# A change to a kernel

A Trainium2 kernel in raw Bass for eight cores. Each change is traced through the code before it is run; then its result is given, and at the end why.

## The inputs

From the reference program:

~~~python
D_MODEL = 1024
BATCH = 2
SEQ = 16384
DEPTH = 1
N_MEM = 256
D_FF = 2816
D_CONV = D_MODEL
CONV_WIDTH = 31
D_SGU = D_MODEL
SGU_GROUPS = 4
CHUNK = 128
X_HEADS = 4
X_HEAD_DIM = D_MODEL // X_HEADS
D_IN = 2 * D_CONV + 2 * D_SGU + 2 * D_MODEL
EPS_RMS = 1e-6
EPS_LN = 1e-5
def setup_inputs(seed: int = 0) -> dict:
    key = jax.random.key(seed)
    ks = jax.random.split(key, 32)
    def dense(k, shape, fan_in):
        return jax.random.normal(k, shape, jnp.float32) * (fan_in ** -0.5)
    def gain(k, shape):
        return 1.0 + 0.02 * jax.random.normal(k, shape, jnp.float32)
    def small(k, shape):
        return 0.02 * jax.random.normal(k, shape, jnp.float32)
    L = DEPTH
    return {
        "x": jax.random.normal(ks[0], (BATCH, SEQ, D_MODEL), jnp.float32),
        "mem": jax.random.normal(ks[1], (BATCH, N_MEM, D_MODEL), jnp.float32),
        "ffn1_norm": gain(ks[2], (L, D_MODEL)),
        "ffn1_w_gu": dense(ks[3], (L, D_MODEL, 2 * D_FF), D_MODEL),
        "ffn1_w_down": dense(ks[4], (L, D_FF, D_MODEL), D_FF),
        "mix_norm": gain(ks[5], (L, D_MODEL)),
        "w_in": dense(ks[6], (L, D_MODEL, D_IN), D_MODEL),
        "b_in": small(ks[7], (L, D_IN)),
        "conv_w": dense(ks[8], (L, CONV_WIDTH, D_CONV), CONV_WIDTH),
        "conv_b": small(ks[9], (L, D_CONV)),
        "conv_ln_g": gain(ks[10], (L, D_CONV)),
        "conv_ln_b": small(ks[11], (L, D_CONV)),
        "w_a_out": dense(ks[12], (L, D_CONV, D_MODEL), D_CONV),
        "sgu_ln_g": gain(ks[13], (L, D_SGU)),
        "sgu_ln_b": small(ks[14], (L, D_SGU)),
        "sgu_w": dense(ks[15], (L, SGU_GROUPS, CHUNK, CHUNK), CHUNK),
        "sgu_b": gain(ks[16], (L, SGU_GROUPS, CHUNK)),
        "w_b_out": dense(ks[17], (L, D_SGU, D_MODEL), D_SGU),
        "w_out": dense(ks[18], (L, D_MODEL, D_MODEL), D_MODEL),
        "xattn_norm": gain(ks[19], (L, D_MODEL)),
        "mem_norm": gain(ks[20], (L, D_MODEL)),
        "w_q": dense(ks[21], (L, D_MODEL, D_MODEL), D_MODEL),
        "w_kv": dense(ks[22], (L, D_MODEL, 2 * D_MODEL), D_MODEL),
        "w_o": dense(ks[23], (L, D_MODEL, D_MODEL), D_MODEL),
        "ffn2_norm": gain(ks[24], (L, D_MODEL)),
        "ffn2_w_gu": dense(ks[25], (L, D_MODEL, 2 * D_FF), D_MODEL),
        "ffn2_w_down": dense(ks[26], (L, D_FF, D_MODEL), D_FF),
        "final_norm": gain(ks[27], (D_MODEL,)),
    }
~~~

## The kernel

This version passes the check below. Parts that the changes do not touch are left out, as marked.

~~~python
import contextlib
import numpy as np
import concourse.bass as bass
import concourse.mybir as mybir
from concourse.bass_utils import run_bass_kernel_spmd
F32 = mybir.dt.float32
BF16 = mybir.dt.bfloat16
AF = mybir.ActivationFunctionType
ALU = mybir.AluOpType
AX = mybir.AxisListType
P = 128
D = 1024
DC = 8
DFF = 2816
FC = 22
TT = 512
NMEM = 256
HALO = 32
NCORES = 8
SEQ = 16384
SLOT_ELEMS = 4096
NSLOT = 7
EPS_RMS = 1e-6
EPS_LN = 1e-5
V_G_FFN1, V_G_MIX, V_G_XAT, V_G_MEM, V_G_FFN2, V_G_FIN = 0, 8, 16, 24, 32, 40
V_BIN = 48
V_CONVB, V_CLNG, V_CLNB = 96, 104, 112
V_SLNG = 120
V_SLNB = V_SLNG + 8
V_HMASK = V_SLNB + 8
NV = V_HMASK + 1
NBANK = 6
NSQ = 6
POOL_FROM = 2
NTF = 4
NST = 3
STW = TT + HALO
def gate_up(tag):
    return [("gu", "gu" + tag, jj) for jj in range(11)]
def down(tag):
    return [("down", "dn" + tag, c) for c in range(DC)]
class Count:
    def __init__(self):
        self.n = {}
    def up(self, name, by=1):
        self.n[name] = self.n.get(name, 0) + by
        return self.n[name]
    def at(self, name):
        return self.n.get(name, 0)
class Tables:
    def __init__(self, NT):
        self.plan, self.done_at = [], []
        self.bank, self.tf, self.sq, self.rs, self.conv = [], [], [], [], []
        self.padd = []
        self.n = Count()
        self.norm(("xn_rdy", self.n.up("xn_rdy", DC)))
        for i in range(4):
            self.stage([("cols", "wkv", i)], "kv_rdy", 4)
        self.each("wst_rdy", 1)
        self.each("b2_rdy", 1)
        for i in range(2):
            self.stage([("cols", "wq", i)], "mk_rdy", 8)
        self.halo_norm("xh1_rdy")
        self.norm(("xn1_rdy", self.n.up("xn1_rdy", DC)))
        self.norm(("xn_rdy", self.n.up("xn_rdy", DC)))
        for i in range(2):
            self.stage([("cols", "wo", i)], "mk_rdy", 8)
        self.begin = []
        for it in range(NT):
            self.begin.append(len(self.plan))
            if it == 0:
                self.ffn_pair()
            elif it > 1:
                self.ffn("1")
            if it != 1:
                self.norm(None, it >= POOL_FROM)
                here = len(self.rs) - 1
            if it == 0:
                self.halo_norm("xh2_rdy")
            self.glu(halo=it == 0)
            self.rs[here] = ("at_rdy", self.n.at("at_rdy"))
            self.mixer(it)
            self.norm(None)
            self.attention()
            self.norm(None, it >= POOL_FROM)
            here = len(self.rs) - 1
            if 0 < it < NT - 1:
                self.norm(("xn1_rdy", self.n.up("xn1_rdy", DC)), it >= POOL_FROM)
            self.ffn("2", raw=True)
            self.rs[here] = ("h_rdy", self.n.at("h_rdy"))
            if it == 0:
                self.norm(None)
                here = len(self.rs) - 1
            self.norm(("y_rdy", self.n.up("y_rdy", DC)), it >= POOL_FROM)
        self.begin += 2 * [len(self.plan)]
        self.loads = []
        loads = Count()
        for w in range(len(self.plan)):
            self.loads.append(loads.up((w % NSLOT, self.cast(w))))
    def cast(self, w):
        if self.plan[w][0] == "mem":
            return False
        return w < self.begin[1] or w < self.begin[2] and self.late(w)
    def late(self, w):
        return self.plan[w][1] not in ("gu1", "dn1") and self.plan[w][2] % 2 == 1
    def stored(self, w):
        return self.cast(w) and w >= self.begin[0] and (w >= self.begin[1] or not self.late(w))
    def each(self, name, count, by=1):
        self.bank += [(name, self.n.up(name, by)) for _ in range(count)]
    def take(self, names):
        self.plan += names
        self.done_at += [None for _ in names]
    def give(self, count):
        for _ in range(count):
            self.done_at[self.done_at.index(None)] = len(self.bank)
    def stage(self, names, rdy, count):
        self.take(names)
        self.each(rdy, count)
        self.give(len(names))
    def norm(self, last, by_pool=False):
        if by_pool:
            self.padd.append((len(self.sq), self.n.at("padd")))
        for c in range(DC - 1):
            if by_pool:
                self.sq.append(("padd", self.n.up("padd") if c else self.n.at("padd") + 1))
            else:
                self.sq.append(("sq_free", self.n.up("sq_free")))
        if by_pool:
            self.n.up("padd")
        self.sq.append(("ns_full", self.n.up("ns_full")))
        self.n.up("sq_full", DC)
        self.rs.append(last)
    def halo_norm(self, rdy):
        self.sq.append(("ns_full", self.n.up("ns_full")))
        self.n.up("sq_full")
        self.rs.append((rdy, self.n.up(rdy, DC)))
    def gate(self, rdy, raw):
        full = self.n.up("tf_full")
        self.bank.append(("graw", self.n.up("graw")) if raw else ("tf_full", full))
        self.bank.append((rdy, self.n.up(rdy)))
        self.tf.append(self.bank[-1])
    def ffn(self, tag, raw=False):
        for name in gate_up(tag):
            self.take([name])
            for _ in range(2):
                self.gate("hid_rdy", raw)
            self.give(1)
        for name in down(tag):
            self.stage([name], "h_rdy", 1)
    def ffn_pair(self):
        for name in gate_up("1"):
            self.take([name])
            for _ in range(2):
                self.gate("hid_rdy", False)
            self.each("hh_rdy", 1)
            for _ in range(2):
                self.gate("hid1_rdy", False)
            self.give(1)
        for name in down("1"):
            self.take([name])
            self.each("h_rdy", 1)
            self.each("hd_rdy", 1)
            self.each("h1_rdy", 1)
            self.give(1)
    def glu(self, halo):
        for p in range(2):
            self.take([("cols", "win", p), ("cols", "win", 2 + p)])
            for _ in range(4):
                self.gate("at_rdy", True)
            if halo:
                self.each("halo_rdy", 1)
            self.give(2)
    def mixer(self, it):
        for p in range(2):
            self.stage([("cols", "win", 6 + p)], "vb_rdy", 4)
        by_pool = it >= POOL_FROM
        if by_pool:
            base = self.n.at("padd")
            self.padd.append((len(self.sq), base))
            self.n.up("padd", 2 * DC - 2)
        for p in range(2):
            self.take([("cols", "cv", p), ("cols", "win", 4 + p)])
            for c in range(4 * p, 4 * p + 4):
                last = c == DC - 1
                if by_pool and not last:
                    self.sq += [("padd", base + 2 * max(c, 1) - 1), ("padd", base + 2 * max(c, 1))]
                else:
                    self.sq.append(("sq_free", self.n.up("sq_free")))
                    self.sq.append(("stat_full", it + 1) if last else ("sq_free", self.n.up("sq_free")))
                self.each("sq_full", 1, 2)
                self.conv.append(len(self.bank))
                self.each("u_rdy", 1)
            self.give(2)
        for p in range(2):
            self.take([("cols", "win", 10 + p)])
            for _ in range(4):
                self.each("gb_rdy", 1)
                self.each("sp_rdy", 1)
            self.give(1)
        for p in range(2):
            self.stage([("cols", "wb", p)], "t2_rdy", 4)
        for p in range(2):
            self.take([("cols", "win", 8 + p), ("cols", "wa", p)])
            for _ in range(4):
                self.gate("mg_rdy", raw=False)
            self.give(2)
        for p in range(2):
            self.stage([("cols", "wout", p)], "h_rdy", 4)
    def attention(self):
        self.take([("mem", "mk", 0), ("mem", "mk", 1), ("mem", "vw", 0), ("mem", "vw", 1)])
        self.each("e_rdy", 6, 2)
        self.each("pt_rdy", 1)
        self.each("e_rdy", 1, 2)
        self.each("pt_rdy", 1)
        self.each("e_rdy", 1, 2)
        self.give(2)
        self.each("ha_rdy", 6)
        self.each("pt_rdy", 2)
        self.each("ha_rdy", 2)
        for p in range(2):
            self.each("h_rdy", 4)
            self.give(1)
def build_program(NT):
    nc = bass.Bass("TRN2", target_bir_lowering=False)
    es = contextlib.ExitStack()
    def dram_in(name, shape, dt=F32):
        return nc.dram_tensor(name, list(shape), dt, kind="ExternalInput").ap()
# ... lines 228 to 247 left out
    y_d = nc.dram_tensor("y", [NT, P, DC, TT], F32, kind="ExternalOutput").ap()
    tables = Tables(NT)
    plan, done_at = tables.plan, tables.done_at
    sids = {}
    for desc in plan[tables.begin[0]:]:
        sids.setdefault(desc, len(sids))
    scratch = nc.dram_tensor("wscratch", [len(sids), P, SLOT_ELEMS], BF16, kind="Internal").ap()
    h1dram = nc.dram_tensor("h1scratch", [P, DC, TT], F32, kind="Internal").ap()
    adram = nc.dram_tensor("ascratch", [DC, P, HALO + TT], BF16, kind="Internal")
    def sb(name, shape, dt):
        return es.enter_context(nc.sbuf_tensor("sb_" + name, list(shape), dt))
    def sem(name):
        return es.enter_context(nc.semaphore(name))
# ... lines 261 to 294 left out
    psum = [es.enter_context(nc.psum_tensor("ps%d" % i, [P, TT], F32)) for i in range(8)]
# ... lines 296 to 311 left out
    KT = hid[:, 16:20, :].rearrange("p a (b n) -> p (a b) n", n=NMEM)
    VT = hid[:, 20:24, :].rearrange("p a (b n) -> p (a b) n", n=NMEM)
    vws = [vtok[:, :, :].rearrange("p a (b n) -> p (a b) n", n=TT), xg[:, :, :]]
    c_sem = {k: sem("c_" + k) for k in ("vecs", "gate", "bvb", "mem", "xh")}
    scr_sem = [sem("scr%d" % i) for i in range(len(sids))]
    cslot_sem = [sem("cslot%d" % i) for i in range(NSLOT)]
    wslot_sem = [sem("wslot%d" % i) for i in range(NSLOT)]
# ... lines 319 to 323 left out
    S = {k: sem(k) for k in (
# ... lines 325 to 331 left out
    def hid1(j):
        if j < 8:
            return vtok[:, :, :].rearrange("p a (b n) -> p (a b) n", n=TT)[:, j, :]
        if j < 16:
            return gv[:, 2:4, :].rearrange("p a b -> p (a b)").bitcast(BF16)[:, (j - 8) * TT:(j - 7) * TT]
        return aT[:, j - 16, HALO:HALO + TT]
    def vcol(c):
        return vecs[:, c:c + 1]
    def slot_cols(s):
        return slots_t[:, s, :].rearrange("p (kc n) -> p kc n", n=512)
    def slot_conv(s):
        return slots_t[:, s, :].rearrange("p (g s n) -> p g s n", g=16, s=8)
    def slot_down(s):
        return slots_t[:, s, 0:FC * P].rearrange("p (kc n) -> p kc n", n=P)
    def slot_len(desc):
        return FC * P if desc[0] == "down" else SLOT_ELEMS
    def slot_is_free(e, w):
        v = w - NSLOT
        if v >= 0:
            e.wait_ge(S["pe_grp"], done_at[v])
            if tables.stored(v):
                e.wait_ge(scr_sem[sids[plan[v]]], 16)
    def slot_is_full(e, w):
        e.wait_ge((cslot_sem if tables.cast(w) else wslot_sem)[w % NSLOT], 16 * tables.loads[w])
    def sp_program(e):
        e.dma_start(out=vecs[:, :], in_=vecs_d[:, :]).then_inc(c_sem["vecs"], 16)
        w_n = 0
        s_n = 0
        def load(w):
            s, desc = w % NSLOT, plan[w]
            sid, ne = sids[desc], slot_len(desc)
            slot_is_free(e, w)
            e.wait_ge(scr_sem[sid], 16)
            e.dma_start(out=slots_t[:, s, 0:ne], in_=scratch[sid, :, 0:ne]).then_inc(wslot_sem[s], 16)
        def stores(upto):
            nonlocal s_n
            while s_n < upto:
                if tables.stored(s_n):
                    sid, ne = sids[plan[s_n]], slot_len(plan[s_n])
                    slot_is_full(e, s_n)
                    e.dma_start(out=scratch[sid, :, 0:ne], in_=slots_t[:, s_n % NSLOT, 0:ne]).then_inc(scr_sem[sid], 16)
                s_n += 1
        def weights(upto):
            nonlocal w_n
            while w_n < min(upto, len(plan)):
                if not tables.cast(w_n):
                    load(w_n)
                w_n += 1
                stores(w_n if w_n <= tables.begin[1] else w_n - 3)
        def stacks(it, lo, hi):
            for c in range(lo, hi):
                n = it * DC + c
                s = n % NST
                if n >= NST:
                    e.wait_ge(S["pe_grp"], tables.conv[n - NST])
                e.wait_ge(a_sem[c], 16 * (it + 1))
                for j in range(4):
                    src = bass.AP(tensor=adram, offset=c * P * STW + 1 + j, ap=[[4 * STW, 32], [1, 4 * STW - 4]])
                    e.dma_start(out=stack[32 * j:32 * j + 32, s, :, :].rearrange("p g m -> p (g m)")[:, 0:4 * STW - 4],
                                in_=src).then_inc(st_sem[s], 16)
        e.dma_start(out=gv[:, 2:4, :].rearrange("p a b -> p (a b)"), in_=mem_d[:, :]).then_inc(c_sem["mem"], 16)
        e.dma_start(out=gate_s, in_=gate_d[:, :]).then_inc(c_sem["gate"], 16)
        e.dma_start(out=lnst[:, 0, 0:DC * HALO], in_=xh_d[:, :]).then_inc(c_sem["xh"], 16)
        for i in range(2):
            e.dma_start(out=hr[:, i, :, :], in_=x_d[i]).then_inc(x_sem[i], 16)
        e.dma_start(out=bvb[:, :], in_=bvb_d[:, :]).then_inc(c_sem["bvb"], 16)
        for i in range(2):
            e.wait_ge(S["mk_rdy"], 16)
            e.dma_start(out=scratch[sids["mem", "mk", i], :, :],
                        in_=hid[:, 8 * i:8 * i + 8, :]).then_inc(scr_sem[sids["mem", "mk", i]], 16)
        for i in range(2):
            e.wait_ge(S["mk_rdy"], 8 * i + 24)
            e.dma_start(out=scratch[sids["mem", "vw", i], :, :], in_=vws[i]).then_inc(scr_sem[sids["mem", "vw", i]], 16)
        m0 = tables.begin[0] + 19
        weights(m0 + 4)
        e.wait_ge(S["h1_rdy"], DC)
        e.dma_start(out=h1dram[:, :, :], in_=hr[:, 1, :, :]).then_inc(h1_sem, 16)
        stacks(0, 0, 3)
        weights(m0 + 7)
        stacks(0, 3, 8)
        weights(m0 + 20)
        e.wait_ge(S["cs_rdy"], DC)
        e.wait_ge(h1_sem, 16)
        e.dma_start(out=hr[:, 1, :, :], in_=h1dram[:, :, :]).then_inc(x_sem[1], 16)
        weights(tables.begin[1])
        for it in range(1, NT):
            at = tables.begin[it]
            if it > 1:
                weights(at + 6 + NSLOT)
                e.wait_ge(S["y_rdy"], DC * it)
                e.dma_start(out=y_d[it - 1], in_=hr[:, (it - 1) % 2, :, :]).then_inc(y_sem, 16)
            a0 = at + (19 if it > 1 else 0) + NSLOT
            weights(a0 + 2)
            stacks(it, 0, 3)
            if it == 1:
                e.wait_ge(S["y_rdy"], DC)
                e.dma_start(out=y_d[0], in_=hr[:, 0, :, :]).then_inc(y_sem, 16)
            weights(a0 + 6)
            stacks(it, 3, 8)
            weights(a0 + 14)
            if it + 1 < NT:
                i = (it + 1) % 2
                e.wait_ge(S["cs_rdy"], DC * (it + 1))
                e.dma_start(out=hr[:, i, :, :], in_=x_d[it + 1]).then_inc(x_sem[i], 16)
            weights(tables.begin[it + 1])
        e.wait_ge(S["y_rdy"], DC * NT)
        e.dma_start(out=y_d[NT - 1], in_=hr[:, (NT - 1) % 2, :, :]).then_inc(y_sem, 16)
        e.wait_ge(y_sem, 16 * NT)
    def pool_program(e):
        def casts(lo, hi):
            for w in range(lo, hi):
                if tables.cast(w):
                    slot_is_free(e, w)
                    kind, key, j = plan[w]
                    ne = slot_len(plan[w])
                    e.dma_start(out=slots_t[:, w % NSLOT, 0:ne], in_=w_d[key][j]).then_inc(cslot_sem[w % NSLOT], 16)
        n_n = 0
        def total():
            nonlocal n_n
            first, base = tables.padd[n_n]
            n_n += 1
            for c in range(1, DC):
                e.wait_ge(S["sq_full"], first + c + 1)
                if base + c > 1:
                    e.wait_ge(S["padd"], base + c - 1)
                i = (first + c) % NSQ
                e.tensor_tensor(out=sq[:, i, :] if c == DC - 1 else pacc[:, 0, :],
                                in0=sq[:, first % NSQ, :] if c == 1 else pacc[:, 0, :],
                                in1=sq[:, i, :], op=ALU.add).then_inc(S["padd"], 1)
        def totals():
            nonlocal n_n
            first, base = tables.padd[n_n]
            n_n += 1
            for c in range(1, DC):
                for q in range(2):
                    e.wait_ge(S["sq_full"], first + 2 * c + q + 1)
                    before = base + (2 * c - 3 + q if c > 1 else 0)
                    if before:
                        e.wait_ge(S["padd"], before)
                    i = (first + 2 * c + q) % NSQ
                    e.tensor_tensor(out=sq[:, i, :] if c == DC - 1 else pacc[:, q, :],
                                    in0=sq[:, (first + q) % NSQ, :] if c == 1 else pacc[:, q, :],
                                    in1=sq[:, i, :], op=ALU.add).then_inc(S["padd"], 1)
        def centred(it, o):
            n = DC * (it - POOL_FROM)
            e.wait_ge(S["lnv_rdy"], it + 1)
            for c in range(DC):
                e.tensor_tensor(out=hr[:, o, c, :], in0=hr[:, o, c, :], in1=lnst[:, 0, :],
                                op=ALU.subtract).then_inc(S["psub"], 1)
            e.wait_ge(S["lns_rdy"], it + 1)
            for c in range(DC):
                e.wait_ge(S["psub"], n + c + 1)
                e.tensor_tensor(out=hr[:, o, c, :], in0=hr[:, o, c, :], in1=lnrs[:, :], op=ALU.mult).then_inc(S["pmul"], 1)
        casts(0, tables.begin[1])
        for it in range(NT):
            if it >= POOL_FROM:
                total()
            for c in range(DC):
                e.wait_ge(a_sem[c], 16 * (it + 1))
                e.tensor_copy(aT[:, c, 0:HALO], aT[:, c, TT:TT + HALO]).then_inc(S["halo_cp"], 1)
            if it == 0:
                casts(tables.begin[1], tables.begin[2])
            if it >= POOL_FROM:
                totals()
                centred(it, (it + 1) % 2)
                total()
                if it + 1 < NT:
                    total()
                total()
    def pe_program(e):
        k = Count()
        w_n = 0
        g_n = 0
        def bank():
            if g_n >= NBANK:
                name, count = tables.bank[g_n - NBANK]
                e.wait_ge(S[name], count)
            return psum[g_n % NBANK]
        def closed(ins):
            nonlocal g_n
            ins.then_inc(S["pe_grp"], 1)
            g_n += 1
        def slot():
            nonlocal w_n
            slot_is_full(e, w_n)
            w_n += 1
            return (w_n - 1) % NSLOT
        def norm_sum(n=TT, by_token=False):
            m, c = divmod(k.up("norm_sum") - 1, DC)
            if c == 0 and m >= 2:
                e.wait_ge(S["ln_rdy"], m - 1)
            e.wait_ge(S["sq_full"], k.up("sq_full"))
            i = (k.at("sq_full") - 1) % NSQ
            ps = psum[6 + m % 2]
            if by_token:
                for tc in range(4):
                    ins = e.matmul(ps[:, tc:tc + 1], sq[:, i, tc * P:(tc + 1) * P], ones_bf[:, 0:1],
                                   start=c == 0 and tc == 0, stop=c == DC - 1, skip_group_check=True)
            else:
                ins = e.matmul(ps[:, 0:n], ones_bf[:, :], sq[:, i, 0:n], start=c == 0, stop=c == DC - 1)
            ins.then_inc(S["ns_full" if c == DC - 1 else "sq_free"], 1)
        def pool_sum():
            m = k.up("norm_sum", DC) // DC - 1
            e.wait_ge(S["ln_rdy"], m - 1)
            first, base = tables.padd[k.up("pool_sum") - 1]
            e.wait_ge(S["padd"], base + DC - 1)
            k.up("sq_full", DC)
            e.matmul(psum[6 + m % 2][:, :], ones_bf[:, :], sq[:, (first + DC - 1) % NSQ, :],
                     start=True, stop=True).then_inc(S["ns_full"], 1)
        def halo_sum():
            m = k.up("norm_sum", DC) // DC - 1
            if m >= 2:
                e.wait_ge(S["ln_rdy"], m - 1)
            e.wait_ge(S["sq_full"], k.up("sq_full"))
            i = (k.at("sq_full") - 1) % NSQ
            for c in range(DC):
                ins = e.matmul(psum[6 + m % 2][:, 0:HALO], ones_bf[:, :], sq[:, i, c * HALO:(c + 1) * HALO],
                               start=c == 0, stop=c == DC - 1)
            ins.then_inc(S["ns_full"], 1)
        def halo_groups(views, src):
            po = bank()
            for i, (wv, cc) in enumerate(views):
                for c in range(DC):
                    ins = e.matmul(po[:, i * HALO:(i + 1) * HALO], wv[:, c, cc * P:(cc + 1) * P], src[:, c, :],
                                   start=c == 0, stop=c == DC - 1)
            closed(ins)
        def proj(wv, cc, src, n=TT, wait_for=None):
            po = bank()
            for c in range(DC):
                if wait_for:
                    e.wait_ge(S[wait_for], k.up(wait_for))
                ins = e.matmul(po[:, 0:n], wv[:, c, cc * P:(cc + 1) * P], src[:, c, 0:n],
                               start=c == 0, stop=c == DC - 1)
            closed(ins)
        def proj2(wa, ca, wb, cb, src, wait_for, n=TT):
            nonlocal g_n
            pa = bank()
            g_n += 1
            pb = bank()
            g_n -= 1
            for c in range(DC):
                e.wait_ge(S[wait_for], k.up(wait_for))
                ia = e.matmul(pa[:, 0:n], wa[:, c, ca * P:(ca + 1) * P], src[:, c, 0:n], start=c == 0, stop=c == DC - 1)
                if c == DC - 1:
                    closed(ia)
                ib = e.matmul(pb[:, 0:n], wb[:, c, cb * P:(cb + 1) * P], src[:, c, 0:n], start=c == 0, stop=c == DC - 1)
            closed(ib)
        def ffn_up_pair():
            for jj in range(11):
                wv = slot_cols(slot())
                for sub in range(2):
                    if jj == 0 and sub == 0:
                        proj2(wv, 0, wv, 2, xn1, "xn1_rdy")
                    else:
                        proj(wv, sub, xn1)
                        proj(wv, 2 + sub, xn1)
                if jj == 0:
                    e.wait_ge(S["xh1_rdy"], DC)
                halo_groups([(wv, cc) for cc in range(4)], xh1)
                if jj == 0:
                    e.wait_ge(S["xn_rdy"], k.up("xn_rdy", DC))
                for sub in range(2):
                    proj(wv, sub, xn)
                    proj(wv, 2 + sub, xn)
        def ffn_down_pair():
            for c in range(DC):
                wv = slot_down(slot())
                po = bank()
                for j in range(FC):
                    if c == 0:
                        e.wait_ge(S["hid_rdy"], k.up("hid_rdy"))
                    ins = e.matmul(po[:, :], wv[:, j, :], hid[:, j, :], start=j == 0, stop=j == FC - 1)
                closed(ins)
                po = bank()
                e.wait_ge(S["hh_rdy"], 11)
                for j in range(FC):
                    ins = e.matmul(po[:, 0:HALO], wv[:, j, :], hidh[:, j, :], start=j == 0, stop=j == FC - 1)
                closed(ins)
                po = bank()
                e.wait_ge(S["hid1_rdy"], FC)
                for j in range(FC):
                    ins = e.matmul(po[:, :], wv[:, j, :], hid1(j), start=j == 0, stop=j == FC - 1)
                closed(ins)
                if c:
                    norm_sum()
        def ffn_up(src, ready, after):
            for jj in range(11):
                wv = slot_cols(slot())
                for sub in range(2):
                    if jj == 0 and sub == 0:
                        proj2(wv, 0, wv, 2, src, ready)
                    else:
                        proj(wv, sub, src)
                        proj(wv, 2 + sub, src)
                    after(2 * jj + sub)
        def ffn_down(sums):
            for c in range(DC):
                wv = slot_down(slot())
                po = bank()
                for j in range(FC):
                    if c == 0:
                        e.wait_ge(S["hid_rdy"], k.up("hid_rdy"))
                    ins = e.matmul(po[:, :], wv[:, j, :], hid[:, j, :], start=j == 0, stop=j == FC - 1)
                closed(ins)
                for _ in range(sums[c]):
                    norm_sum()
        def glu(it, halo):
            for p in range(2):
                wvv, wvg = slot_cols(slot()), slot_cols(slot())
                for cc in range(4):
                    if p == 0 and cc == 0:
                        proj2(wvg, 0, wvv, 0, xg, "xg_rdy")
                        if it >= POOL_FROM:
                            pool_sum()
                        else:
# ... lines 647 to 655 left out
        def conv(it, c, wc):
            n = it * DC + c
            pc = bank()
            e.wait_ge(st_sem[n % NST], 64 * (n // NST + 1))
            for s in range(8):
                for g in range(4):
                    ins = e.matmul(pc[32 * g:32 * g + 32, :], wc[:, g, s, :], stack[:, n % NST, g, 4 * s:4 * s + TT],
                                   start=s == 0, stop=s == 7)
            closed(ins)
        def conv_sums(c):
            for q in range(2):
                i = k.up("sq_full") - 1
                e.wait_ge(S["sq_full"], i + 1)
                ins = e.matmul(psum[6 + q][:, :], ones_bf[:, :], sq[:, i % NSQ, :], start=c == 0, stop=c == DC - 1)
                if q == 1 and c == DC - 1:
                    ins.then_inc(S["stat_full"], 1)
                else:
                    ins.then_inc(S["sq_free"], 1)
        def pool_stats():
            first, base = tables.padd[k.up("pool_sum") - 1]
            k.up("sq_full", 2 * DC)
            for q in range(2):
                e.wait_ge(S["padd"], base + 2 * DC - 3 + q)
                ins = e.matmul(psum[6 + q][:, :], ones_bf[:, :], sq[:, (first + 2 * DC - 2 + q) % NSQ, :], start=True, stop=True)
                ins.then_inc(S["stat_full" if q else "sq_free"], 1)
        def mixer(it):
            glu(it, halo=it == 0)
            for p in range(2):
                wv = slot_cols(slot())
                for tc in range(4):
                    pv = bank()
                    for c in range(DC):
                        if p == 0 and tc == 0:
                            e.wait_ge(S["xn_rdy"], k.up("xn_rdy"))
                        ins = e.matmul(pv[:, :], xn[:, c, tc * P:(tc + 1) * P], wv[:, c, :], start=c == 0, stop=c == DC - 1)
                    closed(ins)
            e.wait_ge(S["ln_rdy"], k.at("norm_sum") // DC)
            for p in range(2):
                wc, wv = slot_conv(slot()), slot_cols(slot())
                for cc in range(4):
                    c = 4 * p + cc
                    conv(it, c, wc[:, 4 * cc:4 * cc + 4, :, :])
                    proj(wv, cc, xn)
                    if c and it < POOL_FROM:
                        conv_sums(c - 1)
            if it < POOL_FROM:
                conv_sums(DC - 1)
            for p in range(2):
                wv = slot_cols(slot())
                for cc in range(4):
                    c = 4 * p + cc
                    proj(wv, cc, xn)
                    if c == 1 and it >= POOL_FROM:
                        pool_stats()
                    pm = bank()
                    for tc in range(4):
                        if c == 0:
                            e.wait_ge(S["vtok_rdy"], k.up("vtok_rdy"))
                        ins = e.matmul(pm[:, tc * P:(tc + 1) * P], vtok[:, tc, c * P:(c + 1) * P], WsT[:, c // 2, :],
                                       start=True, stop=True)
                    closed(ins)
            for p in range(2):
                wv = slot_cols(slot())
                if p == 0:
                    proj2(wv, 0, wv, 1, hid[:, 0:8, :], "sp_rdy")
                for cc in range(2 if p == 0 else 0, 4):
                    proj(wv, cc, hid[:, 0:8, :])
            for p in range(2):
                wvg, wva = slot_cols(slot()), slot_cols(slot())
                for cc in range(4):
                    proj(wvg, cc, xn)
                    proj(wva, cc, hid[:, 8:16, :], TT, "cs_rdy" if p == 0 and cc == 0 else None)
            e.wait_ge(S["lnv_rdy"], it + 1)
            for p in range(2):
                wv = slot_cols(slot())
                if p == 0:
                    proj2(wv, 0, wv, 1, hid[:, 16:24, :], "mg_rdy")
                for cc in range(2 if p == 0 else 0, 4):
                    proj(wv, cc, hid[:, 16:24, :])
                    if 4 * p + cc >= 2:
                        norm_sum(by_token=True)
# ... lines 737 to 740 left out
            pb = bank()
            g_n -= 1
            for c in range(DC):
                if tc == 0:
                    e.wait_ge(S["xg_rdy"], k.up("xg_rdy"))
                ia = e.matmul(pa[:, :], xg[:, c, tc * P:(tc + 1) * P], mk[0][:, c, :], start=c == 0, stop=c == DC - 1)
                if c == DC - 1:
                    closed(ia)
                ib = e.matmul(pb[:, :], xg[:, c, tc * P:(tc + 1) * P], mk[1][:, c, :], start=c == 0, stop=c == DC - 1)
            closed(ib)
        def scores_last(mk):
            nonlocal g_n
            pa = bank()
            for c in range(DC):
                ins = e.matmul(pa[:, :], xg[:, c, 3 * P:4 * P], mk[0][:, c, :], start=c == 0, stop=c == DC - 1)
            closed(ins)
            g_n += 1
            pb = bank()
            g_n -= 1
            for c in range(DC):
                if c == 4:
                    turn()
                ins = e.matmul(pb[:, :], xg[:, c, 3 * P:4 * P], mk[1][:, c, :], start=c == 0, stop=c == DC - 1)
            closed(ins)
        def turn():
            e.wait_ge(S["pn_rdy"], k.up("pn_rdy"))
            i = (k.at("pn_rdy") - 1) % 2
            pb = bank()[:, :].bitcast(BF16)
            for m in range(DC):
                ins = e.transpose(pb[:, m * P:(m + 1) * P], pn[:, i, m * P:(m + 1) * P], identb[:, :])
            closed(ins)
        def values(it, vw, half):
            e.wait_ge(S["pt_rdy"], k.up("pt_rdy", 2))
            for c in range(DC):
                if half == 0 and c == 6:
                    turn()
                    turn()
                po = bank()
                for m in range(DC):
                    ins = e.matmul(po[:, 0:256], vw[c // 4][:, m, (c % 4) * P:(c % 4 + 1) * P],
                                   pt[:, m, half * 256:(half + 1) * 256], start=m == 0, stop=m == DC - 1)
                closed(ins)
                if half and c >= 4 and it < POOL_FROM:
                    norm_sum()
        def attention(it):
            mk = [slot_cols(slot()), slot_cols(slot())]
            scores(mk, 0)
            norm_sum(by_token=True)
            norm_sum(by_token=True)
            scores(mk, 1)
            scores(mk, 2)
            turn()
            scores_last(mk)
            vw = [slot_cols(slot()), slot_cols(slot())]
            values(it, vw, 0)
            values(it, vw, 1)
        for c in range(DC):
            norm_sum(NMEM)
        for p in range(4):
            wv = slot_cols(slot())
            for cc in range(4):
                proj(wv, cc, xn, NMEM, "xn_rdy" if p == 0 and cc == 0 else None)
        e.wait_ge(S["sguw_rdy"], 1)
        ps = bank()
        for g in range(4):
            ins = e.transpose(ps[:, g * P:(g + 1) * P], sguw_s[:, g, :], ident)
        closed(ins)
        e.wait_ge(S["wst_rdy"], 1)
        ps = bank()
        for g in range(4):
            ins = e.matmul(ps[:, g * P:(g + 1) * P], ones_bf[:, :], WsT[:, g, :], start=True, stop=True)
        closed(ins)
        for p in range(2):
            wv = slot_cols(slot())
            if p == 0:
                e.wait_ge(S["kv_rdy"], 16)
            for cc in range(4):
                for hp in range(2):
                    ps = bank()
                    for h in range(2):
                        for dc in range(2):
                            kc = 4 * hp + 2 * h + dc
                            ins = e.matmul(ps[:, h * NMEM:(h + 1) * NMEM], wv[:, kc, cc * P:(cc + 1) * P], KT[:, kc, :],
                                           start=dc == 0, stop=dc == 1)
                    closed(ins)
        halo_sum()
        for c in range(DC):
            norm_sum()
        for p in range(2):
            wv = slot_cols(slot())
            if p:
                for c in range(DC):
                    norm_sum()
            for m in range(DC):
                ps = bank()
                for dc in range(2):
                    kc = 2 * (m // 2) + dc
                    ins = e.matmul(ps[:, :], VT[:, kc, (m % 2) * P:(m % 2 + 1) * P], wv[:, kc, :], start=dc == 0, stop=dc == 1)
                closed(ins)
        for it in range(NT):
            def after1(j):
                if j == 0 and it:
                    if it > POOL_FROM:
                        pool_sum()
                    else:
                        norm_sum()
            def after2(j):
                if it < POOL_FROM:
                    if j == 0:
                        for c in range(4):
                            norm_sum()
                    if 3 <= j <= 10 and it:
                        norm_sum()
                elif j == 1 or j == 11 and it + 1 < NT:
                    pool_sum()
            if it == 0:
                ffn_up_pair()
                ffn_down_pair()
            elif it > 1:
                ffn_up(xn1, "xn1_rdy", after1)
                ffn_down(8 * [0])
            mixer(it)
            attention(it)
            ffn_up(xg, "xg_rdy", after2)
            if it == 0:
                ffn_down([0, 3, 3, 2, 2, 2, 2, 1])
            else:
                ffn_down([0, 1, 1, 1, 1, 1, 1, 1] if it < POOL_FROM else 8 * [0])
        pool_sum()
    def act_program(e):
        k = Count()
        g_n = 0
        def full(g):
            e.wait_ge(S["pe_grp"], g + 1)
            return psum[g % NBANK]
        def tf_take():
            use = k.up("tf_full") - 1
            if use >= NTF:
                name, count = tables.tf[use - NTF]
                e.wait_ge(S[name], count)
            return use % NTF
        def sq_take():
            use = k.up("sq_full") - 1
            if use >= NSQ:
                name, count = tables.sq[use - NSQ]
                e.wait_ge(S[name], count)
            return use % NSQ
        def square(hc, n=TT):
            i = sq_take()
            e.activation(sq[:, i, 0:n], hc, AF.Square).then_inc(S["sq_full"], 1)
        def chunk_raw(h, gcol, c):
            e.wait_ge(S["h_rdy"], k.up("h_rdy"))
            e.activation(xg[:, c, :], h[:, c, :], AF.Copy, scale=vcol(gcol + c)).then_inc(S["xg_rdy"], 1)
            square(h[:, c, :])
        def rms(n=TT, by_token=False):
            m = k.up("rstd_rdy") - 1
            e.wait_ge(S["ns_full"], m + 1)
            ps = psum[6 + m % 2]
            if m >= 3 and tables.rs[m - 3]:
                name, count = tables.rs[m - 3]
                e.wait_ge(S[name], count)
            if by_token:
                e.activation(rtok[:, 0:4], ps[:, 0:4], AF.Ln, bias=cst[:, 0:1], scale=1.0 / D).then_inc(S["ln_rdy"], 1)
                e.wait_ge(S["ln_rdy"], m + 1)
                e.activation(rtok[:, 4:8], rtok[:, 0:4], AF.Exp, bias=cst[:, 2:3], scale=-0.5).then_inc(S["rstd_rdy"], 1)
            else:
                if m:
                    e.wait_ge(S["rstd_rdy"], m)
                if k.at("lns"):
                    e.wait_ge(S["lns_rdy"], k.at("lns"))
                e.activation(lnms[:, 0:n], ps[:, 0:n], AF.Ln, bias=cst[:, 0:1], scale=1.0 / D).then_inc(S["ln_rdy"], 1)
                e.wait_ge(S["ln_rdy"], m + 1)
                e.activation(rr[:, m % 3, 0:n], lnms[:, 0:n], AF.Exp, scale=-0.5).then_inc(S["rstd_rdy"], 1)
        def gate(g, n, func, **kw):
            t = tf_take()
            ps = full(g)
            e.activation(tmpf[:, t, 0:n], ps[:, 0:n], func, **kw).then_inc(S["tf_full"], 1)
        def gate_raw(func, **kw):
            t = (k.up("tf_full") - 1) % NTF
            e.wait_ge(S["graw"], k.up("graw"))
            e.activation(tmpf[:, t, :], tmpf[:, t, :], func, **kw).then_inc(S["tf_full"], 1)
        def ffn1(it):
            nonlocal g_n
            for j in range(FC):
                gate(g_n, TT, AF.Silu)
                g_n += 2
                if j == 1 and it:
                    rms()
                if j % 2 and it == 0:
                    i = j // 2
                    if i >= 2:
                        e.wait_ge(S["hh_rdy"], i - 1)
                    ps = full(g_n)
                    e.activation(th[:, i % 2, 0:2 * HALO], ps[:, 0:2 * HALO], AF.Silu).then_inc(S["hs_rdy"], 1)
                    g_n += 1
                    for _ in range(2):
                        gate(g_n, TT, AF.Silu)
                        g_n += 2
        def a_store(it, c):
            e.wait_ge(S["at_rdy"], DC * it + c + 1)
            e.dma_start(out=adram.ap()[c], in_=aT[:, c, :]).then_inc(a_sem[c], 16)
        def glu_first():
            nonlocal g_n
            for p in range(2):
                for cc in range(4):
                    gate_raw(AF.Sigmoid, bias=vcol(V_BIN + 8 + 4 * p + cc))
                    g_n += 2
                    if p:
                        e.wait_ge(S["halo_rdy"], 1)
                        a_store(0, cc)
                if p == 0:
                    e.wait_ge(S["hh_rdy"], 11)
                ps = full(g_n)
                for cc in range(4):
                    e.activation(th[:, p, cc * HALO:(cc + 1) * HALO], ps[:, cc * HALO:(cc + 1) * HALO], AF.Sigmoid,
                                 bias=vcol(V_BIN + 8 + 4 * p + cc)).then_inc(S["hg_rdy"], 1)
                g_n += 1
            e.wait_ge(S["halo_rdy"], 2)
            for c in range(4, DC):
                a_store(0, c)
        def mixer(it, o):
            nonlocal g_n
            if it == 0:
                glu_first()
            else:
                for c in range(DC):
                    gate_raw(AF.Sigmoid, bias=vcol(V_BIN + 8 + c))
                    g_n += 2
                    if c:
                        a_store(it, c - 1)
                a_store(it, DC - 1)
            for p in range(2):
                for tc in range(4):
                    e.wait_ge(S["vb_rdy"], k.up("vb_rdy"))
                    vh = gv[:, tc, p * 512:(p + 1) * 512]
                    e.activation(vh, vh, AF.Gelu_apprx_tanh).then_inc(S["gv_rdy"], 1)
                    g_n += 1
            if it:
                e.wait_ge(y_sem, 16 * it)
            else:
                e.wait_ge(h1_sem, 16)
# ... lines 982 to 1009 left out
            for c in range(DC):
                if it >= POOL_FROM:
                    e.wait_ge(S["pmul"], k.up("pmul"))
                else:
# ... lines 1014 to 1021 left out
        def exps(tc, g, g2):
            e.wait_ge(S["nb_rdy"], k.up("nb_rdy"))
            if tc >= 2:
                e.wait_ge(S["pn_rdy"], k.at("pn0") + tc - 1)
            ps = [full(g), full(g2)]
            for h in range(4):
                e.activation(ex[:, tc % 2, h * NMEM:(h + 1) * NMEM], ps[h // 2][:, (h % 2) * NMEM:(h % 2 + 1) * NMEM],
                             AF.Exp, bias=snb[:, tc, h:h + 1], scale=rtok[:, 4 + tc:5 + tc],
                             accum_out=ssm[:, tc, h:h + 1]).then_inc(S["e_rdy"], 1)
        def turned(tc, g):
            ps = full(g)[:, :].bitcast(BF16).rearrange("p (m n) -> p m n", m=DC)
            e.activation(pt[:, :, tc * P:(tc + 1) * P], ps, AF.Copy).then_inc(S["pt_rdy"], 1)
        def attention():
            nonlocal g_n
            exps(0, g_n, g_n + 1)
            exps(1, g_n + 2, g_n + 3)
            turned(0, g_n + 6)
            exps(2, g_n + 4, g_n + 5)
            turned(1, g_n + 8)
            exps(3, g_n + 7, g_n + 9)
            turned(2, g_n + 16)
            turned(3, g_n + 17)
            g_n += 28
            k.up("pn0", 4)
        def ffn2(nxt):
            nonlocal g_n
            for j in range(FC):
                gate_raw(AF.Silu)
                g_n += 2
                if nxt is not None and 2 <= j <= 9:
                    square(nxt[:, j - 2, :])
                if nxt is not None and j == 12:
                    rms()
        def halo_square():
            i = sq_take()
            e.activation(sq[:, i, 0:DC * HALO].rearrange("p (c n) -> p c n", n=HALO), xhr, AF.Square).then_inc(S["sq_full"], 1)
# ... lines 1058 to 1081 left out
        for it in range(NT):
# ... lines 1083 to 1124 left out
    def dve_program(e):
        k = Count()
        g_n = 0
        def full(g):
            e.wait_ge(S["pe_grp"], g + 1)
            return psum[g % NBANK]
        def own(ins):
            ins.then_inc(S["dve_own"], 1)
            e.wait_ge(S["dve_own"], k.up("dve_own"))
        def tf_next():
            use = k.up("tf_full")
            e.wait_ge(S["tf_full"], use)
            return (use - 1) % NTF
        def td_next():
            return (k.up("td") - 1) % 2
        def norm():
            m = k.up("rstd_rdy")
            e.wait_ge(S["rstd_rdy"], m)
            return (m - 1) % 3
        def normalised(h, gcol, i, c, dst, rdy, n=TT):
            e.scalar_tensor_tensor(out=dst[:, c, 0:n], in0=h[:, c, :], scalar=vcol(gcol + c),
                                   in1=rr[:, i, 0:n], op0=ALU.mult, op1=ALU.mult).then_inc(S[rdy], 1)
        def gate_raw(i):
            t = k.at("tf_full") % NTF
            ps = full(g_n)
            e.tensor_tensor(out=tmpf[:, t, :], in0=ps[:, :], in1=rr[:, i, :], op=ALU.mult).then_inc(S["graw"], 1)
        def times_gate(dst, g, n=TT, rdy="hid_rdy"):
            t = tf_next()
            ps = full(g)
            e.tensor_tensor(out=dst, in0=ps[:, 0:n], in1=tmpf[:, t, 0:n], op=ALU.mult).then_inc(S[rdy], 1)
# ... lines 1155 to 1190 left out
        def residual(hc, n, rdy):
            nonlocal g_n
            ps = full(g_n)
            e.tensor_tensor(out=hc, in0=ps[:, 0:n], in1=hc, op=ALU.add).then_inc(S[rdy], 1)
            g_n += 1
        def mixer(h, it, o):
# ... lines 1197 to 1255 left out
            for c in range(DC):
# ... lines 1257 to 1264 left out
                e.tensor_tensor(out=hid[:, c, :], in0=tmpd[:, d, :], in1=hid[:, c, :], op=ALU.mult).then_inc(S["sp_rdy"], 1)
                if it < POOL_FROM:
                    own(e.tensor_tensor(out=hr[:, o, c, :], in0=hr[:, o, c, :], in1=lnst[:, 0, :], op=ALU.subtract))
                g_n += 2
            if it < POOL_FROM:
                e.wait_ge(S["lns_rdy"], it + 1)
            for c in range(DC):
                for cn in range(2 * c, min(2 * c + 2, DC) if it < POOL_FROM else 0):
                    e.tensor_tensor(out=hr[:, o, cn, :], in0=hr[:, o, cn, :], in1=lnrs[:, :],
                                    op=ALU.mult).then_inc(S["accn_rdy"], 1)
# ... lines 1275 to 1289 left out
        def largest(tc, g, g2):
            for q in range(2):
                ps = full(g2 if q else g)
                ins = e.tensor_reduce(smx[:, tc, 2 * q:2 * q + 2], ps[:, :].rearrange("p (h m) -> p h m", h=2), AX.X, ALU.max)
            own(ins)
            if tc == 0:
                norm()
            e.tensor_scalar(snb[:, tc, :], smx[:, tc, :], rtok[:, 4 + tc:5 + tc], -1.0, ALU.mult, ALU.mult).then_inc(S["nb_rdy"], 1)
        def softmax(tc):
            e.wait_ge(S["e_rdy"], k.up("e_rdy", 4))
            if k.at("pn_rdy") >= 2:
                e.wait_ge(S["pe_grp"], turns[k.at("pn_rdy") - 2])
            own(e.reciprocal(src_[:, tc, :], ssm[:, tc, :]))
            e.tensor_tensor(out=pn[:, k.at("pn_rdy") % 2, :].rearrange("p (h m) -> p h m", h=4),
                            in0=ex[:, tc % 2, :].rearrange("p (h m) -> p h m", h=4),
                            in1=src_[:, tc, :].unsqueeze(2).broadcast_to([P, 4, NMEM]), op=ALU.mult).then_inc(S["pn_rdy"], 1)
            k.up("pn_rdy")
        turns = []
        def attention(h):
            nonlocal g_n
            turns.extend(g_n + g + 1 for g in (6, 8, 16, 17))
            largest(0, g_n, g_n + 1)
            largest(1, g_n + 2, g_n + 3)
            softmax(0)
            largest(2, g_n + 4, g_n + 5)
            softmax(1)
            largest(3, g_n + 7, g_n + 9)
            softmax(2)
            softmax(3)
            g_n += 10
            for c in range(DC):
                if c == 6:
                    g_n += 2
                residual(h[:, c, 0:256], 256, "ha_rdy")
            for c in range(DC):
                residual(h[:, c, 256:512], 256, "h_rdy")
        def ffn2(h, nxt):
            nonlocal g_n
            i = norm()
            for j in range(FC):
                gate_raw(i)
                times_gate(hid[:, j, :], g_n + 1)
                g_n += 2
                if nxt is not None and j == 13:
                    i1 = norm()
                if nxt is not None and 14 <= j <= 21:
                    normalised(nxt, V_G_FFN1, i1, j - 14, xn1, "xn1_rdy")
            for c in range(DC):
# ... lines 1338 to 1388 left out
        for it in range(NT):
# ... lines 1390 to 1401 left out
        def _(e):
            sp_program(e)
        @block.tensor
        def _(e):
            pe_program(e)
        @block.scalar
        def _(e):
            act_program(e)
        @block.vector
        def _(e):
            dve_program(e)
        @block.gpsimd
        def _(e):
            pool_program(e)
# ... lines 1416 to 1421 left out
    def fm(v):
        return f(v).reshape(-1, P).T
    def cols(w):
        return f(f(w).reshape(DC, P, -1, 512).transpose(2, 1, 0, 3).reshape(-1, P, SLOT_ELEMS))
    def gate_up(w):
        return f(f(w).reshape(DC, P, 2, 11, 256).transpose(3, 1, 0, 2, 4).reshape(11, P, SLOT_ELEMS))
    def down(w):
        return f(f(w).reshape(FC, P, DC, P).transpose(2, 1, 0, 3).reshape(DC, P, FC * P))
    def features(t):
        return f(t.T.reshape(DC, P, -1).transpose(1, 0, 2))
# ... lines 1432 to 1479 left out
_PROG_CACHE = {}
def _run(inputs, NT=8, trace=False):
    key = NT
    if key not in _PROG_CACHE:
        _PROG_CACHE[key] = build_program(NT)
    nc = _PROG_CACHE[key]
# ... lines 1486 to 1494 left out
def kernel(**inputs):
    out, _ = _run(inputs, NT=SEQ // 4 // TT)
    return out
~~~

## The check

Each version is built for the chip and then run in the instruction-level simulator with its race detector on. The run must end, and the outputs must be finite and agree with the reference within bounds. A version can fail by a data race, a semaphore race, a deadlock, NaN or inf, wrong values, a read of memory that it has not written, or a refusal by the build. The simulator fills memory that was never written with NaN and refuses most reads of bytes that still belong to an earlier tile. The race detector takes semaphore waits and drains, with what follows from them, as order. Queue order serves between TensorE's matmuls and transposes, except in the row-tile case below; on another engine it does not order a compute instruction's write after an earlier compute instruction's read, whatever the distance. It also counts as data races, when nothing orders them, two engines on one PSUM bank and 32-partition quadrant, reads included; two matmuls from different row tiles of one tiling mode into one bank and quadrant; and two Pool instructions in which different Q7 cores both read or both write the same 16 partitions, the cores being counted from each operand's start partition. A wait on an engine's compute instruction covers its earlier compute instructions. Most reads of SBUF or PSUM bytes last written under another tensor's name are refused, padding included.

## Change 1, to the kernel above

~~~diff
--- before.py
+++ after.py
@@ -31,7 +31,7 @@
 NV = V_HMASK + 1
 NBANK = 6
 NSQ = 6
-POOL_FROM = 2
+POOL_FROM = 3
 NTF = 4
 NST = 3
 STW = TT + HALO
@@ -92,7 +92,7 @@
                 self.norm(None)
                 here = len(self.rs) - 1
             self.norm(("y_rdy", self.n.up("y_rdy", DC)), it >= POOL_FROM)
-        self.begin += 2 * [len(self.plan)]
+        self.begin += 3 * [len(self.plan)]
         self.loads = []
         loads = Count()
         for w in range(len(self.plan)):
@@ -100,11 +100,11 @@
     def cast(self, w):
         if self.plan[w][0] == "mem":
             return False
-        return w < self.begin[1] or w < self.begin[2] and self.late(w)
+        return w < self.begin[1] or w < self.begin[3] and self.late(w)
     def late(self, w):
         return self.plan[w][1] not in ("gu1", "dn1") and self.plan[w][2] % 2 == 1
     def stored(self, w):
-        return self.cast(w) and w >= self.begin[0] and (w >= self.begin[1] or not self.late(w))
+        return self.cast(w) and w >= self.begin[0] and (w >= self.begin[2] or not self.late(w))
     def each(self, name, count, by=1):
         self.bank += [(name, self.n.up(name, by)) for _ in range(count)]
     def take(self, names):
@@ -489,8 +489,8 @@
             for c in range(DC):
                 e.wait_ge(a_sem[c], 16 * (it + 1))
                 e.tensor_copy(aT[:, c, 0:HALO], aT[:, c, TT:TT + HALO]).then_inc(S["halo_cp"], 1)
-            if it == 0:
-                casts(tables.begin[1], tables.begin[2])
+            if it < 2:
+                casts(tables.begin[it + 1], tables.begin[it + 2])
             if it >= POOL_FROM:
                 totals()
                 centred(it, (it + 1) % 2)
~~~

### Trace

1. Hunks, in order.
 - `POOL_FROM = 3`: tile 2's RMS sums, conv statistics and centring leave Pool for PE and DVE. Touches `sq`, `pacc`, PSUM banks 6/7, `padd`, `sq_free`, `psub`, `pmul`.
 - `self.begin += 3 * [...]`: NT=8 gives 11 entries.
 - `cast`: the late weights (odd index, not gu1/dn1) of tile 2 are cast by Pool as well as those of tile 1.
 - `stored`: late weights are written to `scratch` in tile 2 instead of tile 1. Touches `scr_sem`, `cslot_sem`, `wslot_sem`.
 - Pool loop: `casts(begin[1], begin[2])` at it=0 and `casts(begin[2], begin[3])` at it=1.

2. `begin` indices: the largest read is `tables.begin[it + 2]` at it=1, that is `begin[3]`. `self.begin += 3 * [...]` covers it even for short NT. Closed.

3. Weight coverage: is any `scratch` row loaded before it is stored, or stored twice? A non-late weight has `w >= begin[0]`, is cast in tile 0 and stored once; in tile 1 `cast` is false for it. A late weight is cast in tiles 0, 1 and 2. In tiles 0 and 1 `w >= self.begin[2] or not self.late(w)` is false; in tile 2 it is true, so there is one store. Its first load is in tile 3, behind `e.wait_ge(scr_sem[sid], 16)`. gu1/dn1 are stored in tile 0 and loaded in tile 2. "mem" rows are stored up front. Closed by the single increment to 16 per sid.

4. Slot reuse: does SP wait on a store it has not issued? `load(w)` waits for the store of w-7; `stores(w_n - 3)` has run through w-4 by then. Pool's cast of w waits for `done_at[w-7]` and that same store. SP's store of s waits for the cast of s, which needs PE only through s-7. No cycle appears here.

5. Pool order: at it=1 the tile 1 halo copies come before `casts(begin[2], begin[3])`, so tile 2's glu gets its halo. Tile 2's halo copies follow the tile 2 casts and are wanted by tile 3. The first `total()` is now at it=3. This ordering closes.

6. Who now sums tile 2's norms on PE? Tables, it=2: `self.norm(None, it >= POOL_FROM)` now gives seven `sq_free` entries and one `ns_full` for the mix norm.
 - FFN2 input norm: `values` gives 4 (`half and c >= 4 and it < POOL_FROM`), and `after2` j=0 gives 4. Total 8.
 - Next xn1 norm: `3 <= j <= 10 and it` gives 8.
 - y norm: `[0, 1, 1, 1, 1, 1, 1, 1]` gives 7, and the eighth comes from `after1(0)` at it=3, where `it > POOL_FROM` is false, so `norm_sum()`. Total 8.
 - Conv: `conv_sums` runs for c 0..7.

7. Mix norm of tile 2: where are its eight `norm_sum` calls? Tile 0 takes seven in `ffn_down_pair` (`if c: norm_sum()`). Tile 1's come through `[0, 3, 3, 2, 2, 2, 2, 1]` in tile 0. Tile 2 takes `elif it > 1: ... ffn_down(8 * [0])`, unchanged: none. `after1(0)` supplies the last sum of tile 1's y norm, not one of these. Then `mixer(2)` calls `glu`, whose first PE action after the slots is `proj2(wvg, 0, wvv, 0, xg, "xg_rdy")`. The branch that could add sums follows it: `if it >= POOL_FROM: pool_sum()` and then `else:`, whose body is left out. Any sums there come after proj2.

8. Can ACT finish `xg` without those sums? `chunk_raw` waits `h_rdy`, writes `xg[:, c, :]`, increments `xg_rdy`, then calls `square`. Let U be the ring use of chunk 0. Chunks 0..5 use U..U+5; their slots belonged to tile 1's y norm, already summed by `after1(0)`. Chunk 6 writes xg, then `sq_take` with use U+6 reads `tables.sq[U]`, which is now `("sq_free", n)` with n the count reached only by PE's sum of chunk 0. ACT stops there, with seven xg chunks out.

9. PE: proj2 loops c=0..7 with `e.wait_ge(S[wait_for], k.up(wait_for))`. The eighth `xg_rdy` comes from `chunk_raw` of chunk 7, queued on ACT behind the blocked square. PE's sum of chunk 0 is queued behind proj2. ACT waits on PE's `sq_free`; PE waits on ACT's `xg_rdy`. Before the change `sq[U]` was `("padd", ...)`, raised by Pool's `total()` independently of PE. ACT's tile loop is left out, but `chunk_raw` is the printed routine that raises `xg_rdy` and it squares after each chunk.

10. Would other engines break the cycle? Pool in tile 2 is casting and has no `total()`; only PE's norm or conv sums raise `sq_free`, and they are in order after proj2.

11. Weighing: storage and casts close. The missing seven sums in tile 2's ffn1 down projection, against a six-slot `sq` ring, stop PE and ACT on every schedule. Forecast: a deadlock in tile 2, before any wrong value could be written for it.

Verdict before the run: it deadlocks (chance of passing: 4 in 100).

### Result

The version deadlocked.

~~~text
DeadlockException: Deadlock detected!
simulate(): machine quiescent with 5 timeline(s) still parked — deadlock:
  Core 0: PE waits for ACT, ACT waits for PE.
  Core 0: PE is stuck at I-8793 (EventSemaphore, just before kernel.py:574): xg_rdy (Sem201) is 55 and must be >= 56. ACT I-25085 (Activation, kernel.py:893) would add 1, but comes 3 instructions after I-25082, where ACT is stuck; 136 more instructions would add to it.
  Core 0: ACT is stuck at I-25082 (EventSemaphore, just before kernel.py:890): sq_free (Sem199) is 114 and must be >= 115. PE I-8798 (Matmult, kernel.py:531) would add 1, but comes 5 instructions after I-8793, where PE is stuck; 83 more instructions would add to it.
  Core 0: PL is stuck at I-32816 (EventSemaphore, just before kernel.py:447): pe_grp (Sem196) is 563 and must be >= 571. PE I-8794 (Matmult, kernel.py:574) would add 1, but comes 1 instruction after I-8793, where PE is stuck; 1267 more instructions would add to it.
  Core 0: SP is stuck at I-403 (EventSemaphore, just before kernel.py:365): pe_grp (Sem196) is 563 and must be >= 571. PE I-8794 (Matmult, kernel.py:574) would add 1, but comes 1 instruction after I-8793, where PE is stuck; 1267 more instructions would add to it.
  Core 0: DVE is stuck at I-29361 (EventSemaphore, just before kernel.py:1150): rstd_rdy (Sem203) is 14 and must be >= 15. ACT I-25094 (Activation, kernel.py:913) would add 1, but comes 12 instructions after I-25082, where ACT is stuck; 28 more instructions would add to it.
~~~

## Trying a fix

Steps 7 to 9 found it: PE holds `proj2` at `xg_rdy` 55 of 56 while ACT holds at `sq_free` 114 of 115. Seven `norm_sum` calls must run between tile 2's ffn1 down groups; glu's left-out branch likely supplies the eighth, as in tile 0.

~~~diff
--- before.py
+++ after.py
@@ -859,5 +859,5 @@
             elif it > 1:
                 ffn_up(xn1, "xn1_rdy", after1)
-                ffn_down(8 * [0])
+                ffn_down([0, 1, 1, 1, 1, 1, 1, 1] if it < POOL_FROM else 8 * [0])
             mixer(it)
             attention(it)
~~~

PE now sums chunk c - 1 after closing down group c, so `sq_free` rises and ACT can square chunk 6, which stands ahead of the eighth `xg_rdy` that `proj2` needs. `after1(0)` still finishes tile 1's y norm first, so the order in `tables.sq` holds. The risk lies in the left-out branch of `glu`, which must add exactly one sum, and in left-out ACT or DVE lines that may treat tile 2 specially. Tile 0's pattern supports one sum. Chance of passing: 88 in 100.

The patched version passed the check.

The run confirms that seven sums in tile 2's down projection let the program end with values in bounds; it was not run on a chip. The patch cures the fault and gives up no part of the change. The single sum in `glu`'s left-out branch was a guess that the pass bears out. At `NT` = 3, which no run covers, the final unconditional `pool_sum()` would find no entry in `tables.padd`.

## Why change 1 failed

The rule that decides the case comes from the code and the message: each queue waits in order, so a sum queued behind `proj2` cannot release a slot that ACT needs before `proj2` can finish. Before the change `it > 1` meant `it >= POOL_FROM`, and Pool's `total()` released those slots by `padd` without `proj2`. By the code a chip would hang too (not run).

The trace in hindsight. The forecast of the deadlock was right, by the true cause. Step 7 decided it, finding no sum of tile 2's mix norm ahead of its `proj2`; steps 8 and 9 closed the cycle.

Step 2 is false in "the largest read is `tables.begin[it + 2]` at it=1, that is `begin[3]`": `weights(tables.begin[it + 1])` at it=7 reads `begin[8]`; the list has 11 entries, so the read is in range. Step 10's "only PE's norm or conv sums raise `sq_free`" omits `pool_stats`, which raises it with q=0, also on PE and later. Its "Pool in tile 2" is Pool's trip it=1, casting tile 2's weights.

Steps 7 to 9 leaned on left-out lines in `glu` and ACT's tile loop; the message's instructions bear them out. The patched version's pass settles steps 3 to 5 for the check.

To carry over. When a threshold that moves work between engines is changed, check every schedule whose branch coincided with the old threshold, such as `it > 1`, for work the newly moved tile now needs. Count how many ring slots the producer can fill before the consumer's first release in its queue.
